# A change to a kernel

A Trainium2 kernel in Tile. Each change is traced through the code before it is run; then its result is given, and at the end why.

## The inputs

From the reference program:

~~~python
D_MODEL = 1024
BATCH = 1
SEQ = 256
DEPTH = 2
CHUNK = 64
HEAD_DIM = 64
SWA_HEADS = 8
SWA_KV_HEADS = 2
SWA_GROUP = SWA_HEADS // SWA_KV_HEADS
SWA_WINDOW = 128
SWA_WIN_CHUNKS = (SWA_WINDOW + CHUNK - 1) // CHUNK
RWKV_HEADS = 4
RWKV_W_RANK = 64
RWKV_A_RANK = 64
RWKV_G_RANK = 128
RWKV_GN_EPS = 64e-5
FOX_HEADS = 4
FOX_BLOCK = 128
DSA_HEADS = 4
IDX_HEADS = 4
IDX_DIM = 64
DSA_TOPK_MAX = 256
DSA_BLOCK = 128
D_FF = 2816
N_EXPERTS = 8
TOP_K = 2
D_FF_EXPERT = 1408
N_DENSE = (DEPTH + 1) // 2
N_MOE = DEPTH // 2
N_BRANCHES = 4
DN_ALPHA = (2 * DEPTH) ** 0.25
DN_BETA = (8 * DEPTH) ** -0.25
LN_EPS = 1e-5
ATTN_SCALE = HEAD_DIM ** -0.5
IDX_SCALE = IDX_DIM ** -0.5
IDX_W_SCALE = IDX_HEADS ** -0.5
SWA_Q = SWA_HEADS * HEAD_DIM
SWA_KV = SWA_KV_HEADS * HEAD_DIM
RWKV_W = RWKV_HEADS * HEAD_DIM
FOX_W = FOX_HEADS * HEAD_DIM
DSA_W = DSA_HEADS * HEAD_DIM
MIX_WIDTHS = (SWA_Q, RWKV_W, FOX_W, DSA_W)
MIX_WIDTH = SWA_Q + RWKV_W + FOX_W + DSA_W
D_IN = sum(IN_GROUPS)
def setup_inputs(seed=0):
    out = dict(first_inputs(seed))
    for name, value in second_inputs(seed + 1).items():
        if name != "x":
            out[name + "_2"] = value
    return out
def setup_inputs(seed=0):
    import zlib
    import numpy as np
    out = dict(_drawn_inputs(seed))
    spreads = {}
    factors = {'swa_sinks': 8.0,
     'rwkv_w_up': 8.0,
     'rwkv_a0': 7.995,
     'rwkv_k_k': 8.0,
     'rwkv_k_a': 3.975,
     'rwkv_gn_g': 4.98,
     'rwkv_gn_b': 7.933,
     'gate_bias': 3.769,
     'router_b': 4.769,
     'b_mod_2': 2.89,
     'norm_mix_2': 8.0,
     'moba_q_norm_2': 8.0,
     'moba_k_norm_2': 8.0,
     'moba_out_norm_2': 8.0,
     'diff_q_norm_2': 8.0,
     'diff_k_norm_2': 8.0,
     'diff_lambda_2': 4.545,
     'diff_subln_2': 8.0,
     'norm_ffn_2': 7.114}
    for name, (base, spread) in spreads.items():
        noise = np.random.default_rng([zlib.crc32(name.encode()), seed]).standard_normal(out[name].shape)
        drawn = base * np.exp(spread * noise) if base else spread * noise
        out[name] = __import__('jax').numpy.asarray(drawn.astype(out[name].dtype))
    for name, factor in factors.items():
        out[name] = (out[name] * factor).astype(out[name].dtype)
    return out
~~~

## The kernel

This version passes the check below. Parts that the changes do not touch are left out, as marked.

~~~python
import math
from contextlib import ExitStack
import numpy as np
import concourse.bass as bass
import concourse.tile as tile
from concourse import mybir
F32 = mybir.dt.float32
F32R = mybir.dt.float32r
I32 = mybir.dt.int32
U8 = mybir.dt.uint8
AF = mybir.ActivationFunctionType
OP = mybir.AluOpType
# ... lines 13 to 15 left out
P = 128
S = 256
NT = 2
DM = 1024
KT = DM // P
DEPTH = 2
HD = 64
ALPHA = (2 * DEPTH) ** 0.25
# ... lines 24 to 29 left out
NE = 8
NEG = -1.0e30
KAPPA = -0.5 * math.exp(-0.5)
ROPE_THETA = 500000.0
C_RWKV, C_FOX, C_DSA, C_GATE = 768, 1792, 2564, 3272
# ... lines 35 to 47 stand in the diff
    def __init__(self, srcs, k, n):
        self.srcs, self.k, self.n = srcs, k, n
def units(w, rows, cols, kk):
# ... lines 51 to 53 left out
    while r < rows[1]:
        k = min(kk, (rows[1] - r) // P)
        srcs, o = [], 0
        for a, b in cols:
            srcs.append((w[r : r + k * P, a:b], o))
            o += b - a
        out.append(Unit(srcs, k, n))
        r += k * P
    return out
# ... lines 63 to 69 stand in the diff
        K, nc = self.K, self.K.nc
        while self.di < min(self.limit, n) and self.di - self.si < RAWB + (RAWX if K.xp else 0):
            u = self.us[self.di]
            raw = K.raw()
            rv = raw[:, : u.k * u.n].rearrange("p (k n) -> p k n", k=u.k)
            for ap, c0 in u.srcs:
# ... lines 76 to 81 stand in the diff
        if self.si < self.di and self.si - self.dn < WB:
            u = self.us[self.si]
            w = u.k * u.n
            raw = self.raw.pop(self.si)
# ... lines 86 to 92 stand in the diff
            self.load()
    def take(self, n):
        r = []
        for _ in range(n):
            while self.si <= self.ti:
# ... lines 98 to 103 stand in the diff
    def done(self):
        self.dn = self.ti
class Lazy:
    def __init__(self, K):
        self.K, self.d = K, {}
    def __getitem__(self, i):
        if i not in self.d:
            self.d[i] = self.K.b2(dt=F32R)
        return self.d[i]
class Model:
    ENG = {"EngineType.PE": "PE", "EngineType.DVE": "DVE", "EngineType.Activation": "ACT",
           "EngineType.Pool": "POOL", "EngineType.SP": "SP"}
    def __init__(self):
        self.free = {"PE": 0.0, "DVE": 0.0, "ACT": 0.0, "POOL": 0.0, "SP": 0.0}
# ... lines 118 to 130 stand in the diff
        if eng == "ACT":
            return 210 + 0.98 * n if op == "Activation" else 170 + 0.86 * n
        if op in ("Memset", "Iota"):
            return 100 + 0.85 * n
# ... lines 135 to 160 stand in the diff
            if self.transposing:
                ns = 109
        else:
            ns = self.cost(eng, op, n) + (90 if eng == "DVE" else 190) * (len(outs) > 1)
        t = self.free[eng]
        for a in ins:
            t = max(t, self.w.get(a, 0.0))
        for a in outs:
            t = max(t, self.r.get(a, 0.0))
            if eng != "PE":
                t = max(t, self.w.get(a, 0.0) - lag)
        self.free[eng] = end = t + ns
# ... lines 173 to 175 left out
        for a in ins:
            self.r[a] = max(self.r.get(a, 0.0), end)
        for a in outs:
            self.w[a] = end + lag
# ... lines 180 to 186 stand in the diff
        self.tc, self.nc, self.i, self.out = tc, tc.nc, ins, out
        self.hook = self.model.note
# ... lines 189 to 193 left out
        self.wp = pool("wp", bufs=2)
        self.sp = pool("sp", bufs=2)
        self.bp = pool("bp", bufs=1)
        self.pp = pool("pp", bufs=4, space=PSUM)
# ... lines 198 to 200 left out
        self.xp = None
        self.nraw = 0
# ... lines 203 to 208 stand in the diff
        self.n += 1
        kw = {} if bufs is None else {"bufs": bufs}
        if hasattr(self, "acct"):
            b = int(np.prod(shape[1:])) * (1 if dt == U8 else 4)
            k = {id(self.cp): "cp", id(self.wp): "wp", id(self.sp): "sp", id(self.bp): "bp"}.get(id(pool), "?")
            self.acct[k, tag] = max(self.acct.get((k, tag), 0), b * (bufs or (2 if k == "sp" else 1)))
# ... lines 215 to 221 stand in the diff
        return self.model.free["PE"]
    @clock.setter
    def clock(self, t):
        self.model.free["PE"] = t
    def c(self, shape, tag, dt=F32):
        return self.t(self.cp, list(shape), tag, dt)
    def s(self, shape, tag, dt=F32, bufs=None):
        pool = self.s1 if tag in STACK1 else self.sp
        return self.t(pool, list(shape), tag, dt, bufs)
    def raw(self):
        n = self.nraw % (RAWB + (RAWX if self.xp else 0))
        self.nraw += 1
        if n < RAWB:
            return self.t(self.wp, [P, 1024], "raw", bufs=RAWB)
        return self.t(self.xp, [P, 1024], "raw", bufs=RAWX)
    def more_raw(self):
        self.es1.close()
        self.xp = self.es.enter_context(self.tc.tile_pool(name="xp", bufs=1))
        self.nraw = RAWB
    def b2(self, shape=(P, 2, S), dt=F32):
        return self.t(self.bp, list(shape), "b2", dt, bufs=B2)
    def acc(self):
        return self.t(self.pp, [P, 512], "acc")
    def sm(self):
        return self.t(self.pp, [P, 512], "sm")
    def mark(self, name):
        if hasattr(self, "marks"):
            self.marks.append((int(self.nc.get_next_instruction_name().split("-")[1]), name))
# ... lines 250 to 254 left out
    def tr(self, out, in_, ident):
        self.model.transposing = True
        r = self.nc.tensor.transpose(out, in_, ident)
        self.model.transposing = False
        return r
    def spawn(self, gen, name):
        b = Bg(gen, name)
        b.ready = self.clock
        self.bgs.append(b)
        return b
    def advance(self, b):
        self.mark(b.name)
# ... lines 267 to 294 stand in the diff
        self.mark(self.main)
    def acquire(self, what, n):
        while self.free[what] < n:
            yield 300
        self.free[what] -= n
    def release(self, what, n):
        self.free[what] += n
    def phase(self, name):
        self.main = name
# ... lines 304 to 307 left out
    def mm_w(self, ps, w, x, start, stop):
        (wh, wl), (xh, xl) = w, x
        self.mm(ps, wh, xh, start, False)
        self.mm(ps, wh, xl, False, False)
        self.mm(ps, wl, xh, False, stop)
    def mm_x(self, ps, x, w, start, stop):
        (wh, wl), (xh, xl) = w, x
        self.mm(ps, xh, wh, start, False)
        self.mm(ps, xh, wl, False, False)
        self.mm(ps, xl, wh, False, stop)
    def consts(self):
# ... lines 319 to 323 left out
        cmp = lambda tag, op: nc.vector.tensor_scalar(getattr(self, tag), jp[:, :P], 0.0, None, op0=op)
# ... lines 325 to 331 left out
        self.onesr = self.c([P, P], "onesr", F32R)
        nc.vector.tensor_copy(self.onesr, self.ones)
# ... lines 334 to 348 left out
        self.slots = self.c([P, P], "slots")
        nc.gpsimd.iota(self.slots, pattern=[[1, P]], base=0, channel_multiplier=0,
                       allow_small_or_imprecise_dtypes=True)
# ... lines 352 to 382 left out
    def rows_to_cols(self, rows, tag):
# ... lines 384 to 388 left out
        o, at = 0, []
# ... lines 390 to 394 left out
        ps = self.sm()
# ... lines 396 to 399 left out
    def layer_consts(self, l, L):
# ... lines 401 to 405 left out
        c, at = yield from self.rows_to_cols(rows, f"cols{l}")
        L.update(mu=c[:, at[0] : at[0] + 8], kk=c[:, at[3] : at[3] + 2], rk=c[:, at[5] : at[5] + 2])
# ... lines 408 to 414 left out
        L.update(w0h=h[:, 0:2], a0h=h[:, 2:4], gbh=h[:, 4:36], kah=h[:, 36:38], ka1=h[:, 38:40])
# ... lines 416 to 426 left out
        L.update(wa=wa, gu=gu, gn=gn, sinks=sk[:, :8], fb=sk[:, 8:])
# ... lines 428 to 451 left out
    def cols_T(self, ps, us, c, xT):
        for u, (wh, wl) in enumerate(us):
            for k in range(4):
                xh, _ = self.xk(xT, u * 4 + k)
# ... lines 456 to 458 left out
        for u, (wh, wl) in enumerate(us):
            for k in range(4):
                _, xl = self.xk(xT, u * 4 + k)
# ... lines 462 to 465 left out
        ps = self.acc().rearrange("p (a b) -> p a b", a=2)
# ... lines 467 to 477 left out
        ps = [[self.acc() for _ in range(2)] for _ in range(NT)]
# ... lines 479 to 503 left out
    def ln_stats(self, z, eps):
        nc = self.nc
        bs = self.s([P, 2, 6], "ln_bs")
# ... lines 507 to 526 left out
    def rms_apply(self, x, h, st, rows):
        nc = self.nc
        for n in range(2):
            nc.vector.scalar_tensor_tensor(h[n], x[n], st[:, 2:3], rows[0][n], op0=OP.mult, op1=OP.mult)
            eng = nc.vector if n else nc.gpsimd
            eng.tensor_add(h[n], h[n], rows[1][n])
    def normed_T(self, update, stats, apply, src, after):
        nc = self.nc
        xT = self.new_xT()
        lows = []
# ... lines 537 to 567 left out
        ps = self.sm()
# ... lines 569 to 571 left out
    def soft_max(self, ps, masks, sink=None):
# ... lines 573 to 611 left out
        ps = [self.scores(*qk[h]) for h in range(2)]
# ... lines 613 to 627 left out
        ps = self.sm()
# ... lines 629 to 658 left out
    def mix(self, ps, mu):
        nc = self.nc
        raw = self.s([P, 2, S + 1], "mixraw", bufs=1)
# ... lines 662 to 669 left out
    def mixer(self, l, xT, lc, L, before_out):
        nc = self.nc
        self.phase("in_V")
        V = [self.b2((P, 456)) for _ in range(NT)]
        for t, ps in enumerate(self.nat_chunk(xT, 456)):
            nc.scalar.copy(V[t], ps)
        self.join(lc)
        mu = L["mu"]
# ... lines 678 to 683 left out
        side = {1: self.spawn(self.rwkv(l, lo, k0, rr, vv, L, oh, ol), "rwkv")}
# ... lines 685 to 690 left out
        side[2] = self.spawn(self.fox(fq, fk, V, L, oh, ol), "fox")
# ... lines 692 to 694 left out
        kx = [self.b2() for _ in range(2)]
# ... lines 696 to 698 left out
        dq = self.b2()
        nc.scalar.mul(dq, self.pair_T(xT), 0.125)
        side[3] = self.spawn(self.dsa(qi, kx, dq, V, oh, ol), "dsa")
        del qi, dq
        sq = [self.b2() for _ in range(2)]
        for c in range(2):
            nc.scalar.mul(sq[c], self.pair_T(xT), 0.125)
        side[0] = self.spawn(self.swa(sq, kx, V, L, oh, ol), "swa")
        del sq, kx, V
        gt, mt, mh, ml = {}, {}, [], []
        off = (0, 4, 6, 8, 10)
        nb = 0
        for what, b in PLAN:
            self.phase(f"{what}{b}")
# ... lines 713 to 719 stand in the diff
                continue
            self.join(side[b])
            nb += 1
            rows = range(off[b], off[b + 1])
            ws = self.W.take(len(rows))
            for c in range(4):
                ps = self.acc().rearrange("p (a b) -> p a b", a=2)
                for j in range(2):
                    s = slice(c * 256 + j * P, c * 256 + (j + 1) * P)
                    for r, (wh, wl) in zip(rows, ws):
                        self.mm_w(ps[:, j], (wh[:, 0, s], wl[:, 0, s]), (oh[r // 2][:, r % 2], ol[r // 2][:, r % 2]),
                                  r == rows[0], r == rows[-1])
                if c == 3:
                    self.W.done()
                self.tick()
                g = gt.pop((c, b))
# ... lines 736 to 741 left out
                if nb == 4:
                    mh.append(self.b2(dt=F32R))
                    ml.append(self.b2(dt=F32R))
# ... lines 745 to 747 left out
            for r in sorted({r // 2 for r in rows}):
                oh.d.pop(r), ol.d.pop(r)
        self.phase("w_out")
        before_out()
        return self.out_proj(lambda k: (mh[k // 2][:, k % 2], ml[k // 2][:, k % 2]), KT)
    def swa(self, sq, kx, V, L, oh, ol):
        for pr in range(4):
            g = pr // 2
            qk, vs, sinks = [], [], []
            for h in range(2):
                hp = slice(h * HD, (h + 1) * HD)
                qk.append((sq[pr // 2][hp, pr % 2], kx[0 if h == g else 1][hp, 0]))
                vs.append([V[t][:, g * HD : (g + 1) * HD] for t in range(NT)])
                sinks.append(L["sinks"][:, 2 * pr + h : 2 * pr + h + 1])
            masks = [(self.wmask[:, 0, :P], self.wmask[:, 1])] * 2
            yield from self.attend_pair(qk, masks, sinks, vs,
                                        lambda: (oh[pr // 2][:, pr % 2], ol[pr // 2][:, pr % 2]))
            yield AUTO
    def fox(self, fq, fk, V, L, oh, ol):
        nc = self.nc
        z = self.s([P, NT, 4], "fz")
        e = self.s([P, NT, 4], "fe")
        for t in range(NT):
            nc.vector.tensor_add(z[:, t], V[t][:, 384:388], L["fb"])
# ... lines 772 to 778 left out
        ps = self.sm()
# ... lines 780 to 782 left out
        c = self.s([P, NT, 4], "fc")
        nc.vector.tensor_copy(c, ps[:, :8].rearrange("p (a b) -> p a b", a=2))
        ncol = self.s([P, NT, 4], "fnc")
        nc.vector.tensor_scalar(ncol, c, -1.0, None, op0=OP.mult)
        yield AUTO
        for pr in range(2):
            masks, qk, vs = [], [], []
            for h in range(2):
                n = 2 * pr + h
                ck = self.sm()
# ... lines 793 to 799 stand in the diff
                                               op0=OP.add, op1=OP.add)
                masks.append((mk[:, :P], mk[:, P:]))
                hp = slice(h * HD, (h + 1) * HD)
                qk.append((fq[hp, pr], fk[hp, pr]))
                vs.append([V[t][:, 128 + n * HD : 128 + (n + 1) * HD] for t in range(NT)])
            yield AUTO
            yield from self.attend_pair(qk, masks, None, vs, lambda: (oh[3][:, pr], ol[3][:, pr]))
            yield AUTO
    def dsa(self, qi, kx, dq, V, oh, ol):
        nc = self.nc
        wi = self.s([P, NT, 4], "dwi")
# ... lines 811 to 814 left out
        for t in range(NT):
            nk = (t + 1) * P
            sc = self.s([P, 256], "dsc")[:, :nk]
            for n in range(4):
# ... lines 819 to 822 left out
                rl = self.s([P, 384], "tmp", bufs=3)
                nc.scalar.activation(rl[:, :nk], ps[:, :nk], AF.Relu, scale=0.125)
                if n == 0:
                    nc.vector.tensor_scalar(sc, rl[:, :nk], wi[:, t, 0:1], None, op0=OP.mult)
                else:
# ... lines 828 to 840 stand in the diff
            nc.vector.tensor_scalar(sl[t], scs[t], -3.2e38, NEG, op0=OP.is_gt, op1=OP.mult)
        for pr in range(2):
            qk = []
            for h in range(2):
                hp = slice(h * HD, (h + 1) * HD)
                qk.append((dq[hp, pr], kx[0 if h == 0 else 1][hp, 1]))
            vs = [[V[t][:, 388:452] for t in range(NT)]] * 2
            yield from self.attend_pair(qk, [sl, sl], None, vs, lambda: (oh[4][:, pr], ol[4][:, pr]))
            yield AUTO
    def rwkv(self, l, lo, k0, rr, vv, L, oh, ol):
        nc = self.nc
        wa, gu = L["wa"], L["gu"]
        v4 = lambda x: x.rearrange("p a (t c) -> p a t c", t=NT)
        tw = self.s([P, S], "r_tw", bufs=1)
# ... lines 855 to 863 left out
        for j in range(2):
            nc.scalar.activation(tz[:, j], zw[:, j], AF.Tanh, bias=L["w0h"][:, j : j + 1], scale=0.5)
            nc.scalar.activation(ta[:, j], za[:, j], AF.Tanh, bias=L["a0h"][:, j : j + 1], scale=0.5)
        kk = self.b2()
        for j in range(2):
            nc.vector.tensor_scalar(kk[:, j], k0[:, j], L["kk"][:, j : j + 1], None, op0=OP.mult)
# ... lines 870 to 878 left out
        mid = self.s([P, 2, NT, 1], "r_mid")
# ... lines 880 to 883 left out
        nc.scalar.activation(px, ct, AF.Exp, scale=KAPPA)
        nc.scalar.activation(ip, ct, AF.Exp, scale=-KAPPA)
# ... lines 886 to 900 left out
        B, K = ta, k0
# ... lines 902 to 904 left out
        nc.vector.tensor_mul(v4(K), v4(kp), ip[:, :, :, 1:])
        fac = self.s([P, 2], "r_fac", bufs=1)
        nc.vector.tensor_mul(fac, px[:, :, 0, P], ip[:, :, 1, 0])
        rk = q
        for j in range(2):
            nc.vector.scalar_tensor_tensor(rk[:, j], rr[:, j], L["rk"][:, j : j + 1], kp[:, j], op0=OP.mult, op1=OP.mult)
        sg = self.s([P, S], "r_tw", bufs=1)
        nc.scalar.activation(sg, lo[:, 1], AF.Tanh, scale=0.5)
# ... lines 913 to 920 left out
        if not hasattr(self, "lev"):
# ... lines 922 to 931 left out
        for n, src in enumerate((B, K)):
# ... lines 933 to 938 left out
        for t in range(NT):
            for n in range(4):
# ... lines 941 to 945 left out
                self.mm(ps[:, :256], B[hp, j, t * P : (t + 1) * P], ar, True, True)
                self.mm(ps[:, 256:], K[hp, j, t * P : (t + 1) * P], ar, True, True)
# ... lines 948 to 954 stand in the diff
            nc.sync.dma_start(M[n * 8 : (n + 1) * 8], zd[n].rearrange("(b w) -> b w", b=8)[:, : 16 * P]
                              .rearrange("b (r c) -> b r c", r=16)[:, :, :16])
# ... lines 957 to 960 left out
        pr = self.s([HD, 16, 16], "r_X", bufs=4)
        for r in range(1, 16):
            o = pr[:, :r, :r]
            nc.vector.tensor_tensor(o, tm[:, :r, 0, :r].rearrange("p k c -> p c k"),
# ... lines 965 to 971 stand in the diff
        cm = self.s([P, 8, 2, 16], "r_X", bufs=4)
        nc.sync.dma_start(cm.rearrange("p s f c -> p s (f c)"),
# ... lines 974 to 986 left out
        for v in range(3):
            b, last = 16 << v, v == 2
            half = lambda ap, e: ap.rearrange("p (n e b) -> p n e b", e=2, b=b)[:, :, e]
            Xs = {}
            for (t, j), T in Tt.items():
                n = HD if last else P
                px_ = self.sm()[:, : 2 * n].rearrange("p (a b) -> p a b", a=2)
                for h in range(2):
                    self.mm(px_[:, h], Z[t, 2 * j + h][:, 0], T[:, 0, h, :n], True, True)
# ... lines 996 to 1002 stand in the diff
                for h in range(2):
                    if last:
# ... lines 1005 to 1008 left out
                if last:
                    nc.vector.tensor_copy(T[:HD, 1, :, HD:], pu[:HD, 1])
                else:
                    for f in range(2):
# ... lines 1013 to 1019 stand in the diff
        for t in range(NT):
            r1s, sas = [], []
            for j in range(2):
# ... lines 1023 to 1029 left out
                r1 = self.s([P, P], "r_r1")
                nc.scalar.copy(r1, p1[:, :P])
                r1s.append(r1)
            yield AUTO
            for j in range(2):
# ... lines 1035 to 1037 left out
                sa = self.s([P, P], "r_sa")
                nc.scalar.copy(sa, p2[:, :P])
                sas.append(sa)
# ... lines 1041 to 1061 left out
            ys = self.s([P, 256], "r_ys")
            nc.scalar.copy(ys, py)
            bs = self.s([P, 4, 6], "r_bs")
# ... lines 1065 to 1099 left out
    def ffn(self, xT, before_out):
# ... lines 1101 to 1169 left out
    def load_router(self):
        nc, i = self.nc, self.i
        raw = self.s([P, KT, NE], "rt_w", bufs=1)
        nc.sync.dma_start(raw, i["router_w"][0].rearrange("(k p) e -> p k e", p=P))
        rb = self.s([P, NE], "rt_b", bufs=1)
        nc.sync.dma_start(rb, bcast(i["router_b"][0:1], NE))
        w = self.s([P, KT, 2 * NE], "rt_wh", F32R, 1)
        self.split(w[:, :, :NE], w[:, :, NE:], raw)
        self.router = w, rb
# ... lines 1179 to 1182 left out
        ps = self.sm()
# ... lines 1184 to 1209 left out
        ps = self.sm()
# ... lines 1211 to 1272 left out
    def experts(self, D, cwr, xn, W, last=None):
# ... lines 1274 to 1347 left out
        for e in range(NE + 1):
# ... lines 1349 to 1360 left out
            if last and e % 2 == 1 and e < NE - 1:
                xg[e // 2 + 1] = self.gather(D, xn, e // 2 + 1)
            if e < NE:
                cols(e, 2)
                if e == NE - 1:
                    hidden_T()
                    if last:
                        last()
        return y
    def moe(self, box, xd, rows, pre, mod, gains):
        nc = self.nc
        self.phase("route")
        xT = box.pop()
        pre.clear()
        x = box.pop()
        xn = [[[self.b2((P, 512), F32R) for _ in range(2)] for _ in range(NT)] for _ in range(2)]
# ... lines 1377 to 1385 left out
        def last():
            box.append(self.load_x(xd))
            pre["rows"] = self.load_rows(mod[1:2], mod[0:1], own=True)
            pre["rows1"] = self.load_rows(*rows)
            self.join(gains)
        y = self.experts(D, cwr, xn, self.W, last)
        z = box.pop()
# ... lines 1393 to 1396 left out
        n = nc.values_load(cnt[0:1, 0:1], min_val=0, max_val=S)
        with self.tc.If(n > P):
            x2 = self.load_x(xd)
            xn = [[[self.b2((P, 512), F32R) for _ in range(2)] for _ in range(NT)] for _ in range(2)]
            for t in range(NT):
                for n in range(2):
                    self.split(xn[0][t][n], xn[1][t][n], x2[t][n])
            D = self.dispatch(sel, pos, P)
            touch = self.s([P, 8], "touch", bufs=1)
            for r in pre["rows1"]:
# ... lines 1407 to 1448 stand in the diff
            c = slice(m * DM + n * 512, m * DM + (n + 1) * 512)
            nc.sync.dma_start(r[:1], i["b_mod_2"][l : l + 1, c])
            if q:
                nc.sync.dma_start(r[q : q + 1], norm[m][l : l + 1, n * 512 : (n + 1) * 512])
            yield
            yield
            nc.gpsimd.tensor_add(a[:1], a[:1], r[:1])
            ah, al = self.b2((P, 512), F32R), self.b2((P, 512), F32R)
            nc.scalar.copy(ah, a)
            nc.gpsimd.tensor_sub(al, a, ah)
            yield
            yield
            ps = self.sm()
            self.mm(ps[: q + 1], self.onesr[:, : q + 1], ah, True, False)
            self.mm(ps[: q + 1], self.onesr[:, : q + 1], al, False, True)
            r = r[q : q + 1]
            if q:
                nc.vector.scalar_tensor_tensor(r, ps[q : q + 1], 1.0, r, op0=OP.add, op1=OP.mult)
# ... lines 1467 to 1486 stand in the diff
        iv = self.s([P, 8], "rp_iv", bufs=1)
        for k in range(8):
# ... lines 1489 to 1518 left out
    def gains(self, l, G):
        nc, i = self.nc, self.i
        g = self.s([P, 2, 256], "gn", bufs=1).rearrange("p a b -> p (a b)")[:, : 5 * HD].rearrange("p (a b) -> p a b", a=5)
        for n, k in enumerate(("moba_q_norm_2", "moba_k_norm_2", "moba_out_norm_2", "diff_q_norm_2", "diff_k_norm_2")):
# ... lines 1523 to 1541 left out
        G.update(mq=g[:, 0], mk=g[:, 1], mo=g[:, 2], dq=g[:, 3], dk=g[:, 4], sub=sub, nlam=lam[:, 2:3])
# ... lines 1543 to 1550 left out
    def nat_chunk(self, xT, n=512):
        us = self.W.take(4)
        out = []
        for t in range(NT):
            s = slice(t * P, (t + 1) * P)
            ps = self.acc()[:, :n]
            for g, (wh, wl) in enumerate(us):
                for j in range(2):
                    xh, _ = self.xk(xT, 2 * g + j)
# ... lines 1560 to 1563 left out
            for g, (wh, wl) in enumerate(us):
                for j in range(2):
                    _, xl = self.xk(xT, 2 * g + j)
# ... lines 1567 to 1594 left out
        ps = self.sm().rearrange("p (a b) -> p a b", a=4)
# ... lines 1596 to 1634 left out
    def wait_for(self, *bs):
        while not all(b.over for b in bs):
            yield 500
    def moba(self, qT, kT, mv, G, oh, ol):
# ... lines 1639 to 1665 left out
        yield from self.wait_for(*subs)
        yield from self.out_norm(u, den, 8, G["mo"], HD, oh, ol)
    def diff(self, qT, kT, dv, G, oh, ol):
# ... lines 1669 to 1704 left out
        yield from self.wait_for(*subs)
        yield from self.out_norm(u, den, 4, G["sub"], P, oh, ol)
    def layer2(self, l, xT, G, before_out):
# ... lines 1708 to 1717 left out
        def qk(g, name):
            o = [self.b2() for _ in range(2)]
            xs = nat()
            return o, [self.spawn(self.qk_norm(xs[t], g, o, t), name) for t in range(NT)]
        def after(bs, gen):
            yield from self.wait_for(*bs)
            yield from gen
        dq, b0 = qk(G["dq"], "dq")
        dk, b1 = qk(G["dk"], "dk")
        dv = nat()
        d = self.spawn(after(b0 + b1, self.diff(dq, dk, dv, G, oh2, ol2)), "diff")
        mq, b2 = qk(G["mq"], "mq")
        mk, b3 = qk(G["mk"], "mk")
        mv = nat()
        m = self.spawn(after(b2 + b3, self.moba(mq, mk, mv, G, oh, ol)), "moba")
        self.phase("join2")
        self.join(d)
        self.phase("w_out2")
        before_out()
        def rest():
            self.join(m)
# ... lines 1739 to 1741 left out
        return self.out_proj(aT, KT, tail=4, split_at=(4, rest))
    def build(self):
# ... lines 1744 to 1749 left out
        self.W = Stream(self, us)
        self.W.limit = end_moe
        self.phase("start")
        x = self.load_x(i["x"][0])
        self.W.load(4)
        L = {}
        lc = self.spawn(self.layer_consts(0, L), "consts")
        self.advance(lc)
        self.consts()
        none = lambda *a: None
        xT = self.normed_T(none, none, none, lambda t: x[t], none)
        del x
# ... lines 1762 to 1768 stand in the diff
            def f():
                pre["x"] = self.load_x(xd)
                pre["rows"] = self.load_rows(*rows)
            return f
        def lnr(l, n):
            return i["ln_g"][l, n : n + 1], i["ln_b"][l, n : n + 1]
        def xdram():
            return self.t(self.dp, [S, DM], "xd", bufs=2)
        def post(ps, new_xd):
            self.phase("ln")
            x, rows = pre["x"], pre["rows"]
# ... lines 1780 to 1786 left out
        ps = self.mixer(0, xT, lc, L, ahead(xd, *lnr(0, 0)))
        del xT
        xd = xdram()
        _, xT = post(ps, xd)
        self.phase("ffn")
        lc = self.spawn(self.layer_consts(1, L), "consts")
        rope = self.spawn(self.rope_tables(), "rope")
        ps = self.ffn(xT, ahead(xd, *lnr(0, 1)))
        del xT
        xd = xdram()
        _, xT = post(ps, xd)
        more = ahead(xd, *lnr(1, 0))
        ps = self.mixer(1, xT, lc, L, lambda: (more(), self.load_router()))
# ... lines 1800 to 1806 stand in the diff
        box = [x, xT]
        del x, xT
        x = self.moe(box, xd, lnr(1, 1), pre, mod, gains)
        self.W.limit = len(us)
        self.W.load()
        rows1 = pre["rows1"]
        st = [self.ln_stats(x[t], LN_EPS) for t in range(NT)]
        for t in range(NT):
            self.ln_apply(x[t], st[t], rows1)
        update = none
        for l in range(DEPTH):
            for half in range(2):
# ... lines 1819 to 1821 left out
                rows = pre["rows"]
                hs = [[self.b2((P, 512)) for _ in range(2)] for _ in range(NT)]
                xT = self.normed_T(update, lambda t: self.rms_stats(x[t], hs[t]),
                                   lambda t, st: self.rms_apply(x[t], hs[t], st, rows), lambda t: hs[t],
                                   lambda t: self.store_x(xd, x, t))
# ... lines 1827 to 1832 stand in the diff
                        pre["rows"] = self.load_rows(mod[r + 4 : r + 5], mod[r + 3 : r + 4], own=True)
                if half == 0:
# ... lines 1835 to 1840 stand in the diff
                    self.join(gains)
                del xT
                x = pre["x"]
                def update(t, ps=ps, x=x):
                    for n in range(2):
                        g = self.b2((P, 512))
                        nc.vector.tensor_mul(g, ps[t][n], pre["g"][n])
# ... lines 1848 to 1854 left out
_INS = ["x", "w_in", "swa_sinks", "rwkv_mu", "rwkv_w0", "rwkv_w_up", "rwkv_a0", "rwkv_a_up", "rwkv_g_up", "rwkv_k_k",
        "rwkv_k_a", "rwkv_r_k", "rwkv_gn_g", "rwkv_gn_b", "fox_f_bias", "gate_bias", "w_branch", "w_out", "ln_g",
        "ln_b", "ffn_w1", "ffn_w3", "ffn_w2", "router_w", "router_b", "exp_w1", "exp_w3", "exp_w2", "c_2",
        "positions_2", "w_mod_2", "b_mod_2", "norm_mix_2", "w_in_2", "moba_q_norm_2", "moba_k_norm_2",
        "moba_out_norm_2", "diff_q_norm_2", "diff_k_norm_2", "diff_lambda_2", "diff_subln_2", "w_out_2",
        "norm_ffn_2", "w_gate_2", "w_up_2", "w_down_2"]
def kernel(**inputs):
    import concourse.bacc as bacc
    from concourse.bass_utils import run_bass_kernel_spmd
    nc = bacc.Bacc("TRN2", target_bir_lowering=False, num_devices=1, dynamic_dma_scratch_size=4096)
    arrays, aps = {}, {}
    for name in _INS:
        a = np.ascontiguousarray(inputs[name])
        arrays[f"in_{name}_dram"] = a
        aps[name] = nc.dram_tensor(f"in_{name}_dram", a.shape, mybir.dt.from_np(a.dtype), kind="ExternalInput").ap()
    out = nc.dram_tensor("out_0_dram", (1, S, DM), F32, kind="ExternalOutput").ap()
# ... lines 1871 to 1874 left out
~~~

## The check

Each version is built for the chip and then run in the instruction-level simulator with its race detector on. The run must end, and the outputs must be finite and agree with the reference within bounds. A version can fail by a data race, a semaphore race, a deadlock, NaN or inf, wrong values, a read of memory that it has not written, or a refusal by the build. The simulator fills memory that was never written with NaN and refuses most reads of bytes that still belong to an earlier tile. Tile gives a tile its slot at its first write; tiles of one tag take their slots in the order in which the code first writes them, while other ready work may be reordered; a deadlock over slots is found when the kernel is built.

## Change 1, to the kernel above

~~~diff
--- before.py
+++ after.py
@@ -35,13 +35,18 @@
 RAWB = 4
 RAWX = 5
 WB = 6
-B2 = 40
-AUTO = "auto"
-MODS = 2700
-LEAD = 0.0
+B2 = 41
+AUTO, NEXT, CHAIN = "auto", "next", "chain"
+MODS = (2000, 1750)
+CHAINS = ("rwkv", "fox", "dsa", "swa", "moba", "diff", "dq", "dk", "mq", "mk")
+MODS_IN = ("w_out", "ffn", "ffn2")
+LEAD = 2000.0
+SLACK = 300.0
+AHEAD = 4
+BACKLOG = 1500.0
 PLAN = (("gates", 2), ("gates", 3), ("branch", 2), ("gates", 0), ("branch", 3), ("gates", 1), ("branch", 0), ("branch", 1))
-STACK1 = ("m_raw", "m_acc", "m_nm", "m_bm", "r_X", "r_ys", "mixraw", "dsc", "dsel", "r_tw", "r_sa", "r_r1", "r_S",
-          "dm8", "dwi", "fz", "fnc", "fe", "fc", "r_mv", "r_rs", "r_mid", "r_fac", "m_th", "r_bs")
+STACK1 = ("fmask", "gate", "r_X", "r_ys", "mixraw", "dsc", "dsel", "r_tw", "r_sa", "r_r1", "r_S",
+          "dm8", "dwi", "fz", "fnc", "fe", "fc", "r_mv", "r_rs", "r_mid", "r_fac", "r_bs")
 def bcast(row, n):
     return row.to_broadcast([P, n])
 class Unit:
@@ -63,7 +68,7 @@
 class Stream:
     def __init__(self, K, us):
         self.K, self.us = K, us
-        self.raw, self.w = {}, {}
+        self.raw, self.w, self.lows = {}, {}, []
         self.di = self.si = self.ti = self.dn = 0
         self.limit = len(us)
     def load(self, n=10**6):
@@ -76,6 +81,9 @@
                 nc.sync.dma_start(rv[:, :, c0 : c0 + ap.shape[1]], ap.rearrange("(k p) m -> p k m", p=P))
             self.raw[self.di] = raw
             self.di += 1
+    def low(self):
+        if self.lows:
+            self.K.nc.vector.tensor_sub(*self.lows.pop())
     def pump(self):
         K, nc = self.K, self.K.nc
         self.load()
@@ -86,7 +94,8 @@
             wh = K.t(K.wp, [P, 1024], "wh", F32R, bufs=WB)
             wl = K.t(K.wp, [P, 1024], "wl", F32R, bufs=WB)
             nc.scalar.copy(wh[:, :w], raw[:, :w])
-            nc.vector.tensor_sub(wl[:, :w], raw[:, :w], wh[:, :w])
+            self.low()
+            self.lows.append((wl[:, :w], raw[:, :w], wh[:, :w]))
             v = "p (k n) -> p k n"
             self.w[self.si] = (wh[:, :w].rearrange(v, k=u.k), wl[:, :w].rearrange(v, k=u.k))
             self.si += 1
@@ -98,6 +107,8 @@
                 at = self.si
                 self.pump()
                 assert self.si > at, "the weights in use leave no room"
+            if self.si == self.ti + 1:
+                self.low()
             r.append(self.w.pop(self.ti))
             self.ti += 1
         return r
@@ -118,13 +129,16 @@
         self.w, self.r, self.rings = {}, {}, {}
         self.dma = 0.0
         self.piece = 0.0
-        self.transposing = False
+        self.transposing, self.on = False, True
     def tile(self, key, name, bufs):
-        ring = self.rings.setdefault(key, [])
+        ring, _ = self.rings.setdefault(key, ([], bufs))
         if len(ring) >= bufs:
             old = ring[-bufs]
             self.r[name] = max(self.r.get(old, 0.0), self.w.get(old, 0.0))
         ring.append(name)
+    def busy(self, tag, n):
+        ring, bufs = self.rings.get(tag, ((), 0))
+        return max([self.r.get(t, 0.0) for t in ring[-bufs:][:n]] + [self.w.get(t, 0.0) for t in ring[-bufs:][:n]] + [0.0])
     def cost(self, eng, op, n):
         if eng == "DVE":
             return (6.5 if op == "Reciprocal" and n > 16 else 1.12) * n + 155
@@ -135,26 +149,24 @@
         return 200 + 190 * n if n <= 16 else 60 + 2.5 * n
     def note(self, inst):
         eng = self.ENG.get(str(inst.engine))
-        if eng is None:
+        if eng is None or not self.on or not all(hasattr(x, "bass_ap") for x in inst.outs):
             return
         op = str(inst.opcode)
         size = lambda x: math.prod(c for _, c in x.ap[1:])
-        pat = [x for x in (*inst.ins, *inst.outs) if hasattr(x, "memref")]
+        pat = [x for x in (*inst.ins, *inst.outs) if hasattr(x, "bass_ap")]
         if not pat:
             return
         n = max(size(x) for x in pat)
-        ins = [x.memref for x in inst.ins if hasattr(x, "memref")]
-        outs = [x.memref for x in inst.outs if hasattr(x, "memref")]
+        ins = [x.bass_ap.tensor.name for x in inst.ins if hasattr(x, "bass_ap")]
+        outs = [x.bass_ap.tensor.name for x in inst.outs if hasattr(x, "bass_ap")]
         dma, lag = 0, 80
         if "DMA" in op:
             dma = 4 * min(math.prod(c for _, c in x.ap) for x in pat)
             ns, lag = 350 if eng == "SP" else 700, 2000
         elif eng == "PE":
             lag = 150
-            x = inst.ins[0]
             n = size(inst.outs[0])
-            f32r = "float32r" in str(inst.ins[1].dtype)
-            if f32r:
+            if "float32r" in str(inst.ins[0].dtype):
                 ns = 0.4535 * n + 1 if n >= 256 else 213
             else:
                 ns = 426 if n <= 32 else max(214, n / 0.6)
@@ -180,7 +192,7 @@
         self.piece = max(self.piece, end + lag)
 class Bg:
     def __init__(self, gen, name):
-        self.gen, self.name, self.ready, self.over = gen, name, 0.0, False
+        self.gen, self.name, self.ready, self.done, self.over = gen, name, 0.0, 0.0, False
 class Kern:
     def __init__(self, tc, ins, out, dbg=None):
         self.model = Model()
@@ -203,6 +215,7 @@
         self.es.enter_context(tc.manual_schedule())
         self.n = 0
         self.bgs = []
+        self.urgent, self.rows_done = False, 0
         self.W = None
         self.free = {"prob": 4, "pT": 2}
     def t(self, pool, shape, tag, dt=F32, bufs=None):
@@ -215,7 +228,7 @@
         r = pool.tile(shape, dt, tag=tag, name=f"{tag}_{self.n}", **kw)
         n = bufs or (4 if pool is self.pp else 1 if pool in (self.cp, self.dp) else 2)
         if tag != "b2":
-            self.model.tile((id(pool), tag), r.tensor.name, n)
+            self.model.tile(tag if pool is self.pp else (id(pool), tag), getattr(r, "tensor", r).name, n)
         return r
     @property
     def clock(self):
@@ -267,28 +280,35 @@
         try:
             self.model.piece = 0.0
             n = next(b.gen)
-            b.ready = max(self.clock, self.model.piece - LEAD) if n == AUTO else self.clock + (n or 0)
+            b.done = max(b.done, self.model.piece)
+            if n in (AUTO, CHAIN):
+                b.ready = max(self.clock, b.done - (LEAD if n == CHAIN else 0.0))
+                b.done = 0.0
+            else:
+                b.ready = self.clock + (0.0 if n in (None, NEXT) else n)
         except StopIteration:
             b.over = True
             self.bgs.remove(b)
     def tick(self, mark=None):
-        if self.W:
+        f = self.model.free
+        if self.W and (self.W.si - self.W.ti < AHEAD or max(f["DVE"], f["ACT"]) < self.clock + BACKLOG):
             self.W.pump()
         moved = False
         for _ in range(64):
-            r = [b for b in self.bgs if b.ready <= self.clock]
-            if not r:
+            full = self.model.busy("sm", 2) > self.clock + SLACK
+            b = next((b for b in self.bgs if b.ready <= self.clock and not (full and b.name in CHAINS)), None)
+            if not b:
                 break
-            for b in r:
-                self.advance(b)
+            self.advance(b)
             moved = True
         if moved:
             self.mark(self.main)
     def join(self, *bs):
         while not all(b.over for b in bs):
             b = min(self.bgs, key=lambda b: b.ready)
-            if b.ready > self.clock:
-                self.clock = b.ready
+            at = max(b.ready, self.model.busy("sm", 2) if b.name in CHAINS else 0.0)
+            if at > self.clock:
+                self.clock = at
                 if self.W:
                     self.W.pump()
             self.advance(b)
@@ -713,7 +733,8 @@
             if what == "gates":
                 for c in range(4):
                     ps = self.pair_T(xT)
-                    g = gt[c, b] = self.b2()
+                    g = self.s([P, 2, S], "gate", bufs=4) if b in (PLAN[0][1], PLAN[3][1]) else self.b2()
+                    gt[c, b] = g
                     for j in range(2):
                         n = b * KT + 2 * c + j
                         nc.scalar.activation(g[:, j], ps[:, j], AF.Tanh, bias=L["gbh"][:, n : n + 1], scale=0.5)
@@ -793,7 +814,7 @@
                 for t in range(NT):
                     self.mm(ck[:, t * P : (t + 1) * P], ncol[:, t, n : n + 1].to_broadcast([P, P]),
                             self.ident, True, True)
-                mk = self.s([P, 384], "tmp", bufs=3)
+                mk = self.s([P, 384], "fmask", bufs=2)
                 nc.vector.scalar_tensor_tensor(mk[:, :P], ck[:, :P], c[:, 0, n : n + 1], self.cmask[:, P:],
                                                op0=OP.add, op1=OP.add)
                 nc.vector.scalar_tensor_tensor(mk[:, P:], ck[:, :256], c[:, 1, n : n + 1], self.cmask,
@@ -828,13 +849,14 @@
                     nc.vector.scalar_tensor_tensor(sc, rl[:, :nk], wi[:, t, n : n + 1], sc, op0=OP.mult, op1=OP.add)
             nc.gpsimd.memset(sc[:HD, nk - HD : nk], -3.0e38)
             scs.append(sc)
-            yield AUTO
+            yield NEXT
+        yield AUTO
         for r in range(8):
             for t in range(NT):
                 m8 = self.s([P, 8], "dm8", bufs=4)
                 nc.vector.max(m8, scs[t])
                 nc.vector.match_replace(scs[t], m8, scs[t], -3.3e38)
-            yield AUTO
+            yield CHAIN
         sel = self.s([P, 384], "dsel", bufs=1)
         sl = [sel[:, :P], sel[:, P:]]
         for t in range(NT):
@@ -948,7 +970,7 @@
                 nc.vector.copy_predicated(z, self.m4, ps.rearrange("p (a b) -> p a b", a=4))
                 Z[t, n] = z
                 nc.sync.dma_start(zd[t * 4 + n, : P * P].rearrange("(r c) -> r c", r=P), z[:, 0])
-                yield AUTO
+                yield NEXT
         yield AUTO
         M = self.s([HD, 16, 16], "r_X", bufs=4)
         for n in range(8):
@@ -965,7 +987,7 @@
                                     M[:, :r, r].unsqueeze(1).to_broadcast([HD, r, r]), op=OP.mult)
             nc.vector.tensor_reduce(tm[:, r, 0, :r], o, op=OP.add, axis=AX.X)
             if r % 4 == 3:
-                yield AUTO
+                yield CHAIN
         nc.vector.tensor_copy(tm[:, :, 1], tm[:, :, 0].rearrange("p r c -> p c r"))
         td = self.t(self.dp, [HD, 512], "td", bufs=2)
         nc.sync.dma_start(td, tm.rearrange("p r f c -> p (r f c)"))
@@ -996,7 +1018,8 @@
                 X = self.s([P, 2, P], "r_X", bufs=4)
                 nc.scalar.copy(X[:, :, :n], px_)
                 Xs[t, j] = X
-                yield AUTO
+                yield NEXT
+            yield AUTO
             for (t, j), T in Tt.items():
                 X = Xs[t, j]
                 pu = self.sm()[:, :256].rearrange("p (a b c) -> p a b c", a=2, b=2)
@@ -1013,7 +1036,7 @@
                         half2 = lambda ap: ap.rearrange("p h (n e b) -> p h n e b", e=2, b=b)[:, :, :, f]
                         nc.vector.copy_predicated(half2(T[:, f]), half2(self.lev[v][:, f]),
                                                   pu[:, f].rearrange("p h (n b) -> p h n b", b=b))
-                yield AUTO
+                yield NEXT
             yield AUTO
         st = self.s([P, 2, P], "r_S", bufs=1)
         nc.gpsimd.memset(st, 0.0)
@@ -1407,42 +1430,51 @@
                 for a in r:
                     nc.vector.tensor_copy(touch, a[:, :8])
             main, self.W = self.W, None
+            self.model.on = False
             y = self.experts(D, cwr, xn, Stream(self, self.moe_units()))
             self.W = main
+            self.model.on = True
             for t in range(NT):
                 for n in range(2):
                     nc.vector.tensor_add(z[t][n], z[t][n], y[t][n])
         return z
-    def mods(self, mod):
+    def cond(self):
         nc, i = self.nc, self.i
         cc, _ = yield from self.rows_to_cols([i["c_2"].rearrange("o (k p) -> (o k) p", p=P)], "ccol")
         th = self.s([P, KT], "m_th", bufs=1)
         nc.scalar.activation(th, cc, AF.Tanh, scale=0.5)
         nc.vector.tensor_scalar(th, th, 0.5, 0.5, op0=OP.mult, op1=OP.add)
         nc.vector.tensor_mul(cc, cc, th)
+        self.cc = cc
+    def mods(self, mod, l, first=None):
+        nc, i = self.nc, self.i
+        if l == 0:
+            yield from self.wait_for(first)
+            yield from self.cond()
+            while self.main not in MODS_IN:
+                yield 1000
+        cc = self.cc
         norm = {1: i["norm_mix_2"], 4: i["norm_ffn_2"]}
-        order = [(l, m * DM + n * 512, k) for l in range(DEPTH) for m in range(6) for n in range(2)
-                 for k in range(0, KT, 2)]
+        order = [(m * DM + n * 512, k) for m in range(6) for n in range(2) for k in range(KT)]
         raws = []
         def ahead():
             if order:
-                l, o, k = order.pop(0)
-                raws.append(self.s([P, 2, 512], "m_raw", bufs=2))
-                w = i["w_mod_2"][l][k * P : (k + 2) * P, o : o + 512]
-                nc.gpsimd.dma_start(raws[-1], w.rearrange("(k p) m -> p k m", p=P))
-        def steps(l, m, n, w):
-            o = m * DM + n * 512
-            a = w["a"] = self.s([P, 512], "m_acc", bufs=2)
+                o, k = order.pop(0)
+                raws.append(self.b2((P, 512)))
+                nc.sync.dma_start(raws[-1], i["w_mod_2"][l][k * P : (k + 1) * P, o : o + 512])
+        def steps(m, n, w):
             for k in range(KT):
-                if k % 2 == 0:
-                    w["raw"] = raws.pop(0)
-                    ahead()
-                r = w["raw"][:, k % 2]
-                nc.scalar.activation(r if k else a, r, AF.Copy, scale=cc[:, k : k + 1])
+                while self.main not in MODS_IN and not self.urgent:
+                    yield 1000
+                r = raws.pop(0)
+                nc.scalar.activation(r, r, AF.Copy, scale=cc[:, k : k + 1])
                 if k:
-                    nc.gpsimd.tensor_add(a, a, r)
-                yield MODS
-        def finish(l, m, n, w):
+                    nc.gpsimd.tensor_add(w["a"], w["a"], r)
+                else:
+                    w["a"] = r
+                ahead()
+                yield MODS[l]
+        def finish(m, n, w):
             a = w["a"]
             q = HD if m in norm else 0
             r = self.b2((HD + 1, 512))
@@ -1467,20 +1499,21 @@
             else:
                 nc.scalar.copy(r, ps[:1])
             nc.sync.dma_start(mod[l * 6 + m : l * 6 + m + 1, n * 512 : (n + 1) * 512], r)
-        ahead()
+            self.rows_done = l * 12 + m * 2 + n + 1
+        for _ in range(3):
+            ahead()
         yield 4000
         last = None
-        for l in range(DEPTH):
-            for m in range(6):
-                for n in range(2):
-                    w = {}
-                    for k, y in enumerate(steps(l, m, n, w)):
-                        if last and k >= 2:
-                            next(last, None)
-                        yield y
-                    last = finish(l, m, n, w)
+        for m in range(6):
+            for n in range(2):
+                w = {}
+                for k, y in enumerate(steps(m, n, w)):
+                    if last and k >= 2:
+                        next(last, None)
+                    yield y
+                last = finish(m, n, w)
         for _ in last:
-            yield 3000
+            yield AUTO
     def rope_tables(self):
         nc, i = self.nc, self.i
         inv = np.float32(ROPE_THETA) ** (-np.arange(0, 16, 2, dtype=np.float32) / np.float32(16))
@@ -1762,7 +1795,7 @@
         self.W.pump()
         self.W.pump()
         mod = self.t(self.dp, [2 * 6, DM], "mod", bufs=1)
-        mods = self.spawn(self.mods(mod), "mods")
+        mods = self.spawn(self.mods(mod, 0, lc), "mods")
         xd = i["x"][0]
         pre = {}
         def ahead(xd, *rows):
@@ -1800,7 +1833,9 @@
         del xT
         xd = xdram()
         x, xT = post(ps, xd)
+        self.urgent = True
         self.join(mods, rope)
+        self.urgent = False
         self.more_raw()
         G = {}
         gains = self.spawn(self.gains(0, G), "gains")
@@ -1827,6 +1862,11 @@
                 del hs
                 last = l == DEPTH - 1 and half == 1
                 def before(xd=xd, r=r, last=last):
+                    if r == 6:
+                        self.urgent = True
+                        self.join(mods)
+                        self.urgent = False
+                    assert r != 3 or self.rows_done >= 16
                     pre["x"] = self.load_x(xd)
                     (pre["g"],) = self.load_rows(mod[r + 2 : r + 3])
                     if not last:
@@ -1835,6 +1875,8 @@
                     ps = self.layer2(l, xT, G, before)
                 else:
                     self.phase("ffn2")
+                    if not last:
+                        mods = self.spawn(self.mods(mod, 1), "mods")
                     if not last:
                         gains = self.spawn(self.gains(l + 1, G), "gains")
                     ps = self.ffn(xT, before)
~~~

### Trace

1. Hunks in order.
   - Constants: `B2` 40→41, `MODS` becomes a pair, and `STACK1` loses the `m_*` tags and gains `fmask` and `gate`.
   - `Stream`: the `wl` subtraction is deferred into `lows`. `take` may flush it.
   - `Model`: rings carry `bufs`, `busy` is new, and `note` reads `bass_ap`.
   - `Bg`, `tick`, `join`, `advance`: only the emission order changes.
   - `mixer`: two of the four gate groups move from `b2` to `gate`, 4 buffers of [P,2,256].
   - `fox`: the mask moves to `fmask`, 2 buffers of [P,384].
   - `dsa`, `rwkv`: yields are altered.
   - `moe`: the model is switched off inside the If.
   - `mods`: split per layer, with raws in `b2` and loads on `nc.sync`.
   - `build`: layer 1's `mods` is spawned in `ffn2`, with a join at `r == 6` and an assert at `r == 3`.

2. Is `wl` always written before a matmul reads it? `pump` runs `self.low()` and then appends its own triple, so `lows` holds at most one entry, that of unit `si-1`.
   - First trip: unit 0 is pumped (si=1, pending 0). If `take` comes now, ti=0 and `si == ti + 1`, so it is flushed.
   - If unit 1 was pumped first, that pump flushed 0 and left 1 pending. `take` of 0 sees si=2, needs no flush, and 0 is written.
   - Middle trip: ti=10, si=13; the pending unit is 12, and 10 is written.
   - Last trip: ti=N-1, si=N, flushed.
   Every read follows its write in code order.

3. Raw slots under the deferral. After pumping unit s, si=s+1 and `self.load()` allows `di - si < RAWB`, so unit s+4 gets a raw tile while unit s's subtraction is not yet emitted. Five raw tiles then have remaining uses over four slots (units s to s+4). Can that close a cycle?
   - The DMA of s+4 needs slot s released, and that needs the subtraction for s.
   - The subtraction reads raw s (landed) and wh s (copied), and writes wl s, whose slot is guarded by `self.si - self.dn < WB`. None of these depends on the DMA of s+4.
   - A cycle needs another SP transfer stuck behind that DMA while DVE waits for it ahead of the subtraction. An example is `M` in `rwkv`, whose DMA is followed by DVE products. That arises only if SP work is held strictly behind a transfer without a slot. A slot is taken at first write and other ready work may be moved ahead, so the `M` load is free to go first.
   The dependency graph has no cycle; a queue held rigidly would. This stays the most exposed place.

4. Does a pending entry cross into the inner Stream of the If? Before `moe`, `self.W.limit = end_moe` stops `di`. The experts take every unit up to the limit, and the last take has si == ti+1, so `lows` is empty. The inner Stream ends the same way.

5. `gate` ring. PLAN[0][1]=2 and PLAN[3][1]=0. Gates 2 fills four slots, gates 3 uses `b2`, and branch 2 pops (c,2) for c=0..3. Gates 0 then needs four slots, branch 3 follows, gates 1 uses `b2`, and branches 0 and 1 finish. The reuse is sound if branch 2's gate tiles are finished with in branch 2. The lines that fill `mt` are left out, so whether `mt` keeps a gate tile is not visible. On the printed lines the ring fits.

6. `fmask`: each `pr` makes two masks, which `attend_pair` consumes before the next `pr` makes two more. Two buffers suffice, and no other code shares the tag.

7. Lifetime of the closed stack pool. `more_raw` closes `es1`. `gate` and `fmask` are used only in `mixer`, which ends before it. `m_th` leaves STACK1 and goes to `sp`. Layer 1's `mods` uses `b2`, `sm` and `self.cc`; the pool behind `ccol` is in a left-out line, while the sibling tags `cols{l}` outlive their generator in the same way.

8. Space. The stack pool loses 8 KiB (`m_raw`) and 4 KiB (`m_acc`) and gains 8 KiB and 3 KiB. `b2` grows by 2 KiB. The net is about +1 KiB; the total cannot be formed.

9. Operands in `mods`. Raw is [P,512] fp32, loaded from 128 rows of `w_mod_2[l]`. `activation(r, r, AF.Copy, scale=cc[:, k:k+1])` is in place in SBUF. For k=0, `w["a"] = r` is that same scaled tile. For k=1..7 Pool adds SBUF tiles; GpSimd may touch SBUF though not PSUM, as the Trainium skill's PSUM page says. `order` holds 6·2·8=96 entries, with three fetched ahead and one more per step. At trip 96 the list is empty, `ahead` does nothing, and `pop(0)` still finds its raw.

10. `b2` demand from `mods`: three raws ahead, the current `a`, the previous `a`, and r, ah, al, at most about eight against three before. In `mixer` the two moved gate groups return up to four at a time, and `B2` adds one. For layer 0 the loads start only once main is in `MODS_IN`, so the first mixer's busy part sees none. Layer 0 needs about 96·2000 ns, about 190 us, spread over `w_out` and the first `ffn`; whatever is left pauses in the second mixer holding a few slots. No exact sum can be formed from the printed lines.

11. Order of `mod` rows. `rows_done = l*12 + m*2 + n + 1`. At `r == 3` the code reads mod[5], mod[7] and mod[6]. The latter two are l=1, m=0,1, whose last value is 12+2+1+1=16, which is what the assert demands. Getting there takes five groups of eight steps, 40·1750 ns = 70 us. The `ffn2` gate and up products before the call are 2·160 tiles of three products at about 117 ns each, about 112 us. At `r == 6`, mod[8], mod[9] and mod[10] follow a join. At `r == 9`, mod[11] is long written.

12. Can `mods` spin for ever? `wait_for(first)` ends because `mixer` joins `lc`. The loop in `cond`'s caller ends at `w_out`. The loop in `steps` ends by phase or by `urgent`, which is set before both joins. `join` ignores the PSUM gate when advancing, so gated chains still move. `before` reads `mods` from the enclosing scope, and it is rebound before `r == 3`.

13. Changed yields. `NEXT` and `CHAIN` alter only which generator emits next. `r_X` still has four X tiles per level, each read in the following loop. Tile orders the reads and writes through DRAM `zd`, `td` and `mod`.

14. Forecast: the riskiest new access is the deferred `wl` subtraction. Its reads are closed by `if self.si == self.ti + 1: self.low()`, and its raw slot by the subtraction not depending on the waiting load. Left over are a slot deadlock (raw, `gate`, or `b2`) and, less likely, the assert. No fault is certain, so passing is the expected result.

Verdict before the run: it passes the check (chance of passing: 66 in 100).

### Result

The version deadlocked.

~~~text
DeadlockException: Deadlock detected!
Tile raw_667_3611 (needed by I-3612, InstDMACopy from kernel.py::81) is waiting for a slot of tag 'raw' of pool 'wp' (bufs=4); all of that tag's slots are held by raw_649_3534, raw_656_3561, raw_660_3583, raw_664_3599.
If the tiles on a line above must be live at the same time, raise bufs= for their tag or give some of them another tag.
  line 1913, in kernel: with tile.TileContext(nc) as tc:
~~~

## Trying a fix

Step 3 found it: raw_667_3611, written by the load at kernel.py::81, is the fifth raw over four slots (649, 656, 660, 664). `load` must count the raw whose subtraction still sits in `lows`; its window is where the overcommitment arises.

~~~diff
--- before.py
+++ after.py
@@ -74,5 +74,5 @@
     def load(self, n=10**6):
         K, nc = self.K, self.K.nc
-        while self.di < min(self.limit, n) and self.di - self.si < RAWB + (RAWX if K.xp else 0):
+        while self.di < min(self.limit, n) and self.di - self.si + len(self.lows) < RAWB + (RAWX if K.xp else 0):
             u = self.us[self.di]
             raw = K.raw()
~~~

Loaded units not yet copied plus the one pending subtraction now stay within four raw tiles, or nine after `more_raw`, so each load reuses a slot whose last reader is already emitted. With one entry pending, three units may still be ahead, so `pump` keeps advancing and the assert in `take` is safe. The remaining risk is a hidden slot deadlock in `gate`, whose tiles might live on in `mt`, or in `b2`, whose total cannot be formed. Chance of passing: 76 in 100.

The patched version passed the check.

The run confirms that counting `len(self.lows)` removes the deadlock, and that no `gate` or `b2` deadlock lay behind it; the patched version was not run on a chip. "Step 3 found it" is too strong: that step counted five raws over four slots, then held that "The dependency graph has no cycle". The patch cures the fault for the check. It keeps the deferral and gives up one raw tile of prefetch while a subtraction is pending. It is not the only possible mend: where 4 KiB per partition are free, a raw ring with one more buffer than the window counts would also hold the pending tile; that was not run.

## Why change 1 failed

The deciding rule is Tile's: a slot is freed only after all the accessors of its tile, and here one accessor, the deferred `tensor_sub`, comes later in the code than the load that wants the slot.

By data dependence alone the load only waits. Likely the cycle closes because `tc.manual_schedule()` keeps each engine's emitted order. Later SP transfers then sit behind the waiting load, while DVE work emitted before the subtraction needs one of them. The message shows the slots held; it names neither such a transfer nor such DVE work, so this part is inferred.

Before the change, `pump` emitted the subtraction ahead of its closing `self.load()`, so `self.di - self.si` counted every raw tile that still had a reader to come.

On a chip. The build stops while the instructions are being ordered, so no program exists and nothing reaches a chip.

The trace in hindsight. Step 3 reached the right place and dropped it. It named the closing condition, SP work held behind a load without a slot with DVE waiting ahead of the subtraction, and then assumed "the `M` load is free to go first".

That was not checked against `self.es.enter_context(tc.manual_schedule())`, printed as context in the change, which points to emitted order rather than free reordering.

Two more printed lines argued against closing it. `tick` now skips `self.W.pump()` unless AHEAD or BACKLOG allows it, so the pending subtraction can stay unemitted while background pieces put SP and DVE work between. `mods` also moved its `w_mod_2` loads from `nc.gpsimd` to `nc.sync`, adding SP traffic that can sit behind a waiting load.

Step 14 inherited the error: it called the raw slot closed "by the subtraction not depending on the waiting load", which covers direct dependence only and leaves out queue order. The patched version passed with the window alone corrected.

To carry over. When a change defers the last reader of a ring tile, check whether the code can emit the load reusing that slot before the deferred reader. If it can, look for a cycle: count the tiles that still have a reader to come against `bufs`, and under `manual_schedule` include each engine's emitted order as edges.
